# A change to a kernel

A Trainium2 kernel in raw Bass. Each change is traced through the code before it is run; then its result is given, and at the end why.

## The inputs

From the reference program:

~~~python
D_MODEL = 1024
BATCH = 1
SEQ = 256
DEPTH = 2
HEAD_DIM = 64
ATT_HEADS = (D_MODEL // 2) // HEAD_DIM
ATT_WIDTH = ATT_HEADS * HEAD_DIM
DILATED_BRANCHES = ((128, 1), (512, 4), (2048, 16))
ATT_BLOCK = 128
CONV_WIDTH = D_MODEL // 4
CONV_K = 3
GLA_HEADS = 4
GLA_VAL_WIDTH = D_MODEL // 4
GLA_KEY_WIDTH = GLA_VAL_WIDTH // 2
GLA_DV = GLA_VAL_WIDTH // GLA_HEADS
GLA_DK = GLA_KEY_WIDTH // GLA_HEADS
GLA_GATE_RANK = 16
GLA_GATE_TAU = 16.0
GLA_CHUNK = 32
MIX_WIDTH = ATT_WIDTH + CONV_WIDTH + GLA_VAL_WIDTH
IN_WIDTHS = (ATT_WIDTH, ATT_WIDTH, ATT_WIDTH,
             CONV_WIDTH, CONV_WIDTH, CONV_WIDTH,
             GLA_KEY_WIDTH, GLA_KEY_WIDTH,
             GLA_VAL_WIDTH, GLA_VAL_WIDTH,
             GLA_GATE_RANK)
IN_TOTAL = sum(IN_WIDTHS)
D_FF_DENSE = 2816
N_EXPERTS = 8
TOP_K = 2
D_FF_EXPERT = 3584
ROPE_THETA = 10000.0
EPS = 1e-6
NEG = -1e30
kernel_name = "hybrid_dilated_conv_gla_moe_trunk"
_drawn_inputs = setup_inputs
def setup_inputs(seed: int = 0) -> dict:
    key = jax.random.key(seed)
    ks = jax.random.split(key, 20)
    n_dense = (DEPTH + 1) // 2
    n_moe = DEPTH // 2
    nrm = jax.random.normal
    f32 = jnp.float32
    return {
        "x": nrm(ks[0], (BATCH, SEQ, D_MODEL), f32),
        "mix_norm": 1.0 + 0.02 * nrm(ks[1], (DEPTH, D_MODEL), f32),
        "w_in": nrm(ks[2], (DEPTH, D_MODEL, IN_TOTAL), f32) * D_MODEL ** -0.5,
        "w_gate_lr": nrm(ks[3], (DEPTH, GLA_GATE_RANK, GLA_KEY_WIDTH), f32) * GLA_GATE_RANK ** -0.5,
        "b_gate_lr": 0.1 * nrm(ks[4], (DEPTH, GLA_KEY_WIDTH), f32),
        "conv_w": nrm(ks[5], (DEPTH, CONV_K, CONV_WIDTH), f32) * CONV_K ** -0.5,
        "gla_norm": 1.0 + 0.02 * nrm(ks[6], (DEPTH, GLA_VAL_WIDTH), f32),
        "w_out": nrm(ks[7], (DEPTH, MIX_WIDTH, D_MODEL), f32) * MIX_WIDTH ** -0.5,
        "ffn_norm": 1.0 + 0.02 * nrm(ks[8], (DEPTH, D_MODEL), f32),
        "dense_w_gate": nrm(ks[9], (n_dense, D_MODEL, D_FF_DENSE), f32) * D_MODEL ** -0.5,
        "dense_w_up": nrm(ks[10], (n_dense, D_MODEL, D_FF_DENSE), f32) * D_MODEL ** -0.5,
        "dense_w_down": nrm(ks[11], (n_dense, D_FF_DENSE, D_MODEL), f32) * D_FF_DENSE ** -0.5,
        "router": nrm(ks[12], (n_moe, D_MODEL, N_EXPERTS), f32) * D_MODEL ** -0.5,
        "exp_w_gate": nrm(ks[13], (n_moe, N_EXPERTS, D_MODEL, D_FF_EXPERT), f32) * D_MODEL ** -0.5,
        "exp_w_up": nrm(ks[14], (n_moe, N_EXPERTS, D_MODEL, D_FF_EXPERT), f32) * D_MODEL ** -0.5,
        "exp_w_down": nrm(ks[15], (n_moe, N_EXPERTS, D_FF_EXPERT, D_MODEL), f32) * D_FF_EXPERT ** -0.5,
        "final_norm": 1.0 + 0.02 * nrm(ks[16], (D_MODEL,), f32),
    }
def setup_inputs(seed=0):
    import zlib
    import numpy as np
    out = dict(_drawn_inputs(seed))
    spreads = {}
    factors = {'gla_norm': 3.219, 'final_norm': 2.866}
    for name, (base, spread) in spreads.items():
        noise = np.random.default_rng([zlib.crc32(name.encode()), seed]).standard_normal(out[name].shape)
        drawn = base * np.exp(spread * noise) if base else spread * noise
        out[name] = __import__('jax').numpy.asarray(drawn.astype(out[name].dtype))
    for name, factor in factors.items():
        out[name] = (out[name] * factor).astype(out[name].dtype)
    return out
~~~

## The kernel

This version passes the check below. Parts that the changes do not touch are left out, as marked.

~~~python
from contextlib import ExitStack
import numpy as np
import concourse.bass as bass
from concourse import mybir
F32 = mybir.dt.float32
F32R = mybir.dt.float32r
I32 = mybir.dt.int32
U32 = mybir.dt.uint32
U8 = mybir.dt.uint8
ALU = mybir.AluOpType
ACT = mybir.ActivationFunctionType
AX_X = mybir.AxisListType.X
P = 128
D = 1024
SEQ = 256
TT = SEQ // P
KT = D // P
DEPTH = 2
EPS = 1e-6
NEG = -1e30
HEADS = 8
HD = 64
BRANCHES = ((128, 1), (512, 4), (2048, 16))
ROPE_THETA = 10000.0
GH = 4
GK = 32
GV = 64
TAU = 16.0
RANK = 16
F_DENSE = 2816
N_EXP = 8
F_EXP = 3584
FB = 256
UNIT = 2048
RAW = 6
SPLIT = 3
HOMES = SPLIT + 1
MIX_UNITS = 16
DENSE_BLOCKS = F_DENSE // FB
EXP_BLOCKS = F_EXP // FB
DENSE_UNITS = 3 * DENSE_BLOCKS
EXP_UNITS = 3 * EXP_BLOCKS
PAIRS = EXP_BLOCKS // 2
BASE_MIX = (0, MIX_UNITS + DENSE_UNITS)
BASE_DENSE = MIX_UNITS
BASE_MOE = 2 * MIX_UNITS + DENSE_UNITS
LAST = EXP_BLOCKS - 1
EXP_LAPS = EXP_UNITS // RAW
END_UNIT = BASE_MIX[1] - 1
ALL_UNITS = BASE_MOE + N_EXP * EXP_UNITS
HEAVY = 5
# ... lines 52 to 58 stand in the diff
BY_BEGIN = sorted(range(N_EXP), key=BEGIN.__getitem__)
BY_END = sorted(range(N_EXP), key=END.__getitem__)
GATHER_NO = {p: n for n, p in enumerate(BY_BEGIN)}
RETURN_NO = {p: n for n, p in enumerate(BY_END)}
GATHER_AT = {BEGIN[p]: p for p in range(1, N_EXP)}
RETURN_AT = {END[p] + 1: p for p in range(N_EXP - 1)}
FOLDED = [2 * sum(p >= HEAVY for p, _ in ORDER[:i]) for i in range(STEPS + 1)]
assert len(ORDER) == STEPS and BY_END[-1] == N_EXP - 1 and BY_BEGIN[0] == 0
assert DENSE_BLOCKS % 2 == 1 and EXP_BLOCKS % 2 == 0 and EXP_UNITS % RAW == 0
LEVEL_GROUPS = ((0,), (1, 2, 3, 4), (5, 6, 7, 8))
GROUP_OF = {n: g for g, levels in enumerate(LEVEL_GROUPS) for n in levels}
LEVEL_AT = {n: P * levels.index(n) for levels in LEVEL_GROUPS for n in levels}
RSQRT_BITS = float(0x5F3759DF)
RS_K = -(0.5 ** (1.0 / 3.0))
LEVELS = (128, 64, 32, 16, 8, 4, 2, 1)
C_ID, C_TRI, C_ONES, C_STRI, C_IOTA = 0, 128, 256, 384, 512
C_LNC = 640
C_ROPE = C_LNC + 3 * P
C_E8 = C_ROPE + 2 * TT * HD
C_TOK = C_E8 + 8
C_KEY = C_TOK + TT
C_FOLD = C_KEY + N_EXP
C_ALL = C_FOLD + LIGHT_ROWS
NO_ROW = HEAVY * P + (N_EXP - 1 - HEAVY) * LIGHT_ROWS
ROWS = NO_ROW + P
def shape_constants():
    c = np.zeros((P, C_ALL), np.float32)
    i = np.arange(P)
    c[:, C_ID:C_ID + P] = np.eye(P)
    c[:, C_TRI:C_TRI + P] = i[:, None] <= i[None, :]
    c[:, C_ONES:C_ONES + P] = 1.0
    c[:, C_STRI:C_STRI + P] = i[:, None] < i[None, :]
    c[:, C_IOTA:C_IOTA + P] = i[None, :]
    t = np.arange(SEQ)
    diff = t[:, None] - t[None, :]
    count = np.zeros((SEQ, SEQ))
    for window, step in BRANCHES:
        count += (diff >= 0) & (diff % step == 0) & (diff // step <= window // step)
    lnc = np.where(count > 0, np.log(np.maximum(count, 1)), NEG)
    c[:, C_LNC:C_LNC + P] = -lnc[:P, :P]
    c[:, C_LNC + P:C_LNC + 3 * P] = -lnc[P:]
    inv = (1.0 / (np.float32(ROPE_THETA) ** (np.arange(0, HD, 2, dtype=np.float32) / np.float32(HD)))).astype(np.float32)
    ang = (t.astype(np.float32)[:, None] * inv[None, :]).astype(np.float32).astype(np.float64)
    cos = np.concatenate([np.cos(ang), np.cos(ang)], 1)
    sin = np.concatenate([-np.sin(ang), np.sin(ang)], 1)
    rope = np.stack([cos, sin])
    c[:, C_ROPE:C_E8] = rope.reshape(2, TT, P, HD).transpose(2, 0, 1, 3).reshape(P, -1)
    c[:, C_E8:C_E8 + 8] = np.arange(8)
    c[:, C_TOK:C_TOK + TT] = i[:, None] + P * np.arange(TT)
    c[:, C_KEY:C_KEY + N_EXP] = np.arange(N_EXP)[::-1] + 1e5 * (np.arange(N_EXP) == 0)
    c[:, C_FOLD:C_ALL] = i[:, None] % LIGHT_ROWS == np.arange(LIGHT_ROWS)
    m = np.zeros((P, len(LEVELS), P), np.float32)
    for n, half in enumerate(LEVELS[1:]):
        second = i[i % (2 * half) >= half]
        allowed = (i[:, None] // (2 * half) == second[None, :] // (2 * half)) & (i[:, None] % (2 * half) < half)
        m[:, n] = np.concatenate([allowed, allowed], 1)
    m[:, -1] = np.eye(P)
    return c, m
def build(nc, x, stream, w_z, w_gate, conv_w, gla_gain, gains, router, gain_t, consts, masks, out):
    with ExitStack() as ctx:
        def sb(name, shape, dt=F32):
            return ctx.enter_context(nc.sbuf_tensor(name, shape, dt))
        def sem(name):
            return ctx.enter_context(nc.semaphore(name))
        ps = ctx.enter_context(nc.psum_tensor("ps", [P, 8, 512], F32))
# ... lines 124 to 235 left out
        spare = work[:, :].rearrange("p (t d) -> p t d", t=TT)
        hg = (raw[:, 4, 0:512], raw[:, 4, 512:1024])
        row8 = small[:, 148:164].rearrange("p (t e) -> p t e", t=TT)
        fits = small[:, 164:180].rearrange("p (t e) -> p t e", t=TT)
        row_f = small[:, 180:184].rearrange("p (t e) -> p t e", t=TT)
        lg = small[:, 0:16].rearrange("p (t e) -> p t e", t=TT)
        mx8 = small[:, 16:32].rearrange("p (t e) -> p t e", t=TT)
        ixf = small[:, 32:36].rearrange("p (t e) -> p t e", t=TT)
        tops = small[:, 36:68].rearrange("p (n t e) -> p n t e", n=2, t=TT)
        top1, top2 = tops[:, 0], tops[:, 1]
        chosen = small[:, 68:84].rearrange("p (t e) -> p t e", t=TT)
        comb = small[:, 84:100].rearrange("p (t e) -> p t e", t=TT)
        slot = small[:, 100:116].rearrange("p (t e) -> p t e", t=TT)
        tw = small[:, 116:124].rearrange("p (t e) -> p t e", t=TT)
        flag = small[:, 124:132]
        cum = small[:, 132:140]
        sel = small[:, 140:148]
        key = small[:, 192:200]
        pos = small[:, 200:208]
        shift = small[:, 208:216]
        base_f = small[:, 216:224]
        total = small[:, 224:232]
        row_at = small[:, 232:240]
        beats = small[:, 256:320].rearrange("p (e f) -> p e f", e=N_EXP)
        at_pos = small[:, 320:384].rearrange("p (q e) -> p q e", q=N_EXP)
        picked = small[:, 384:512].rearrange("p (t q e) -> p t q e", t=TT, q=N_EXP)
        slot_far = small[:, 512:528].rearrange("p (t e) -> p t e", t=TT)
        slot_pos = small[:, 528:544].rearrange("p (t q) -> p t q", t=TT)
        comb_pos = small[:, 544:560].rearrange("p (t q) -> p t q", t=TT)
        in_x0, in_x1, in_gain0, in_ident, in_cst, in_mask, in_small, in_gain, in_wz = (
            sem(n) for n in ("in_x0", "in_x1", "in_gain0", "in_ident", "in_cst", "in_mask", "in_small", "in_gain", "in_wz"))
        first_in, first_hi, first_lo = sem("first_in"), sem("first_hi"), sem("first_lo")
        gain_ps = sem("gain_ps")
        landed = [sem(f"landed{i}") for i in range(RAW)]
        hi_done, lo_done, unit_used = sem("hi_done"), sem("lo_done"), sem("unit_used")
        dve_chain, act_chain, pool_chain = sem("dve_chain"), sem("act_chain"), sem("pool_chain")
        sq_act, hn_done, hnT_ps, hnT_hi, hnT_lo = (sem(n) for n in ("sq_act", "hn_done", "hnT_ps", "hnT_hi", "hnT_lo"))
        gain_used, first_tile, res_done = sem("gain_used"), sem("first_tile"), sem("res_done")
        wz_h, wz_l, zT_ps, zT_cp, zl_ps = (sem(n) for n in ("wz_h", "wz_l", "zT_ps", "zT_cp", "zl_ps"))
        zlog_done, loga_done, b_ps, b_cp = (sem(n) for n in ("zlog_done", "loga_done", "b_ps", "b_cp"))
        rope_mul, rope_add, qT_ps, kT_ps, qT_cp, kT_cp = (sem(n) for n in ("rope_mul", "rope_add", "qT_ps", "kT_ps", "qT_cp", "kT_cp"))
        v_cp, f_cp, t_cp = sem("v_cp"), sem("f_cp"), sem("t_cp")
        s_ps, s_max, s_exp, pT_ps, pT_cp, att_ps, att_norm, att_T, att_hi, att_lo = (
            sem(n) for n in ("s_ps", "s_max", "s_exp", "pT_ps", "pT_cp", "att_ps", "att_norm", "att_T", "att_hi", "att_lo"))
        conv_u, conv_g, conv_out, conv_hi, conv_lo = (sem(n) for n in ("conv_u", "conv_g", "conv_out", "conv_hi", "conv_lo"))
        dec_sub, dec_exp, qe_done, ke_done, lv_ps, lv_cp, o_ps, o_sq, o_done, oT_ps, oT_hi, oT_lo = (
            sem(n) for n in ("dec_sub", "dec_exp", "qe_done", "ke_done", "lv_ps", "lv_cp", "o_ps", "o_sq", "o_done",
                             "oT_ps", "oT_hi", "oT_lo"))
        class FfnSems:
            def __init__(self, name):
                self.gu_first = sem(f"{name}_gu_first")
                self.silu = sem(f"{name}_silu")
                self.mul = sem(f"{name}_mul")
                self.aT_ps = sem(f"{name}_aT_ps")
                self.aT_hi = sem(f"{name}_aT_hi")
                self.aT_lo = sem(f"{name}_aT_lo")
        fd, fm = FfnSems("dense"), FfnSems("moe")
        rt_g, rt_h, rt_l, lg_ps, lg_exp_in, lg_exp, chosen_done, pos_ps, total_ps, route_done, tok_h, tok_l = (
            sem(n) for n in ("rt_g", "rt_h", "rt_l", "lg_ps", "lg_exp_in", "lg_exp", "chosen_done", "pos_ps", "total_ps", "route_done", "tok_h", "tok_l"))
        place_done, dense_root = sem("place_done"), sem("dense_root")
        half_aT_ps, half_aT_hi, half_aT_lo = sem("half_aT_ps"), sem("half_aT_hi"), sem("half_aT_lo")
        half_tile, row_gain, row_root, row_ready = sem("half_tile"), sem("row_gain"), sem("row_root"), sem("row_ready")
        disp_done, ga_ps, ga_act, ga_dve, gaT_ps, ga_hi, ga_lo, slot_ps, slot_cp, y_hi, y_lo = (
            sem(n) for n in ("disp_done", "ga_ps", "ga_act", "ga_dve", "gaT_ps", "ga_hi", "ga_lo", "slot_ps", "slot_cp", "y_hi", "y_lo"))
        sc_ps, sc_add = sem("sc_ps"), sem("sc_add")
# ... lines 301 to 306 stand in the diff
        spare_w_hi, spare_w_lo = sem("spare_w_hi"), sem("spare_w_lo")
        def load_unit(sp, n, d=0, row=None):
            if n >= RAW:
                sp.wait_ge(lo_done, d * RAW + (n - RAW + 1))
            row = d * RAW + n if row is None else row
            src = stream[row] if isinstance(row, int) else stream[bass.ds(row, 1)].rearrange("a p c -> (a p) c")
            sp.dma_start(raw[:, n % RAW, :], src).then_inc(landed[n % RAW], 16)
        def home(n, part):
            if n == END_UNIT or BASE_MOE <= n < ALL_UNITS and (n - BASE_MOE) % HOMES == SPLIT:
                return spare_w[:, part, :]
            if BASE_MOE <= n < ALL_UNITS:
                return (w_hi, w_lo)[part][:, (BASE_MOE - 1 + (n - BASE_MOE) % HOMES) % SPLIT, :]
            return (w_hi, w_lo)[part][:, (n - (n > END_UNIT)) % SPLIT, :]
        def hi_unit(act, n, d=0):
            act.wait_ge(landed[n % RAW], (d + (n // RAW + 1)) * 16)
            if END_UNIT < n <= END_UNIT + SPLIT:
                act.wait_ge(unit_used, n - SPLIT)
            elif BASE_MOE + SPLIT <= n < ALL_UNITS:
                act.wait_ge(unit_used, n - HOMES + 1)
            elif n >= SPLIT and n != END_UNIT:
                act.wait_ge(unit_used, d * RAW + (n - SPLIT + 1))
            nc.scalar.activation(home(n, 0), raw[:, n % RAW, :], ACT.Copy).then_inc(hi_done, 1)
        def lo_unit(dve, n, d=0):
            dve.wait_ge(hi_done, d * RAW + (n + 1))
            nc.vector.tensor_tensor(home(n, 1), raw[:, n % RAW, :], home(n, 0).bitcast(F32),
                                    ALU.subtract).then_inc(lo_done, 1)
        PASSES = ((0, 0), (1, 0), (0, 1))
        def w(n, part, a, b):
            return home(n, part)[:, a:b]
        def used(eng, n, d=0):
            eng.wait_ge(unit_used, d * RAW + n)
        block = ctx.enter_context(nc.Block())
        @block.sync
        def _(sp):
            sp.dma_start(h[:, 0, :], x[0, 0:P, :]).then_inc(in_x0, 16)
            sp.dma_start(raw[:, 0, 0:UNIT // 2], stream[0, :, 0:UNIT // 2]).then_inc(first_in, 16)
            sp.dma_start(raw[:, 0, UNIT // 2:UNIT], stream[0, :, UNIT // 2:UNIT]).then_inc(landed[0], 16)
            load_unit(sp, 1)
            sp.dma_start(h[:, 1, :], x[0, P:2 * P, :]).then_inc(in_x1, 16)
            load_unit(sp, 2)
            sp.dma_start(cst[:, P:C_ALL], consts[:, P:C_ALL]).then_inc(in_cst, 16)
            for n in range(3, RAW):
                load_unit(sp, n)
            for n in range(RAW, MIX_UNITS):
                load_unit(sp, n)
            with sp.Fori(0, DENSE_UNITS // RAW) as i:
                for j in range(RAW):
                    load_unit(sp, BASE_DENSE + j, i)
            for n in range(BASE_MIX[1] - DENSE_UNITS % RAW, BASE_MOE):
                load_unit(sp, n)
            firsts, pair, downs = (0, 1, 3, 4), (6, 7, 9, 10, 2, 5), (2, 5)
            for j, at in enumerate(firsts):
                load_unit(sp, BASE_MOE + j, row=BASE_MOE + at)
            base = {0: BASE_MOE}
            for i, (p, j) in enumerate(ORDER):
                n = BASE_MOE + 4 + 6 * i
                if i + 4 in GATHER_AT:
                    if len(base) == 1:
                        sp.wait_ge(order_done, 1)
                    q = GATHER_AT[i + 4]
                    base[q] = sp.value_load(base_i[0:1, q:q + 1], min_val=0, max_val=ALL_UNITS - EXP_UNITS)
                if i + 1 < STEPS:
                    q, jq = ORDER[i + 1]
                    for a, at in enumerate(firsts):
                        load_unit(sp, n + a, row=base[q] + (RAW * jq + at))
# ... lines 372 to 388 left out
            with sp.If(n_over > 0):
                with sp.Fori(0, n_over) as k:
# ... lines 391 to 394 left out
                    with sp.Fori(0, PAIRS - 1) as i:
# ... lines 396 to 405 left out
        def _(pool):
# ... lines 407 to 477 left out
            for i in range(STEPS):
                if i + 4 in GATHER_AT:
                    gather(GATHER_AT[i + 4])
                if i in RETURN_AT:
                    p = RETURN_AT[i]
                    pool.wait_ge(y_done, RETURN_NO[p] + 1)
                    if p < HEAVY:
                        pool.dma_start(outs[p * P:(p + 1) * P, :], y_sb).then_inc(y_out, 16)
                    else:
                        lights_out += 1
                        at = HEAVY * P + (p - HEAVY) * LIGHT_ROWS
# ... lines 489 to 503 left out
        def _(act):
# ... lines 505 to 631 left out
                    copy(mixT_hi[:, 6 + f, :], ps[:, 5 + f, 0:SEQ], gg[:, L, f:f + 1]).then_inc(oT_hi, 1)
            def ffn_block(S, tiles, B, par, n, d=0):
                for t in range(tiles):
                    s = t if tiles == 2 else par
                    if t < tiles - 1:
                        act.wait_ge(S.gu_first, B + 1)
                    else:
                        used(act, n, d)
                    nc.scalar.activation(gate_x[:, s, :], ps[:, 4 + s, 0:FB], ACT.Silu,
                                         scale=rs[:, t:t + 1] if tiles == 2 else 1.0).then_inc(S.silu, 1)
            def last_block(n):
                for t in range(TT):
                    if t == 0:
                        act.wait_ge(fd.gu_first, DENSE_BLOCKS)
                    else:
                        used(act, n)
                    nc.scalar.activation(gate_x[:, t, :], ps[:, 4 + t, 0:FB], ACT.Silu, scale=rs[:, t:t + 1]).then_inc(fd.silu, 1)
                    if t == 1:
                        hi_unit(act, END_UNIT + 2)
                    act.wait_ge(half_aT_ps, t + 1)
                    copy(end_aT_hi[:, t, :, :], ps[:, 6, t * FB:(t + 1) * FB].rearrange("p (f q) -> p f q", f=2)).then_inc(half_aT_hi, 1)
            def ffn_aT(S, tiles, B, par):
                act.wait_ge(S.aT_ps, B + 1)
                if tiles == 2:
                    copy(aT_hi[:, :, :, :], ps[:, 6 + par, :].rearrange("p (t f q) -> p t f q", t=2, f=2)).then_inc(S.aT_hi, 1)
                else:
                    copy(aT_hi[:, par, :, :], ps[:, 6 + par, 0:FB].rearrange("p (f q) -> p f q", f=2)).then_inc(S.aT_hi, 1)
            def gathered(k):
                act.wait_ge(ga_ps, k + 1)
                copy(gath[:, 0, :], ps[:, 2, :]).then_inc(ga_act, 1)
            def gather_hi(e, q, bank=2):
                for g in range(2):
                    act.wait_ge(gaT_ps, e * 2 + (g + 1))
                    copy(xT_hi[:, 4 * g:4 * g + 4, q * P:(q + 1) * P],
                         ps[:, bank + g, :].rearrange("p (k s) -> p k s", k=4)).then_inc(ga_hi, 1)
            def gather_hi_heavy(p, g):
                q = p % 2
                act.wait_ge(gaT_ps, GATHER_NO[p] * 2 + (g + 1))
                copy(xT_hi[:, 4 * g:4 * g + 4, q * P:(q + 1) * P],
                     ps[:, 4, :].rearrange("p (k s) -> p k s", k=4)).then_inc(ga_hi, 1)
            def gather_hi_light(p):
                act.wait_ge(gaT_ps, GATHER_NO[p] * 2 + 2)
                copy(xc[:, (p - HEAVY) % 2, :, 0:LIGHT_ROWS], ps[:, 4, :].rearrange("p (k s) -> p k s", k=KT)).then_inc(ga_hi, 2)
            def y_copy(p, n):
                a = 0 if p < HEAVY else 2
                used(act, n)
                if RETURN_NO[p]:
                    act.wait_ge(y_out, 16 * RETURN_NO[p])
                copy(y_sb, ps[:, a:a + 2, :].rearrange("p a d -> p (a d)")).then_inc(y_done, 1)
            def pair_copy(par, n):
                used(act, n)
                copy(g_sb[:, par, :], ps[:, 4 + par, :]).then_inc(pair_copied, 1)
            def light_silu(B, a, count):
                act.wait_ge(fm.aT_ps, B + a + count)
                nc.scalar.activation(gate_y[:, a:a + count, :], ps[:, 6 + a:6 + a + count, 0:P], ACT.Silu).then_inc(fm.silu, count)
            def light_hi(B, a, count):
                act.wait_ge(fm.mul, B + a + count)
                copy(aT_hi[:, a:a + count, :, 0:LIGHT_ROWS],
                     act_y[:, a:a + count, :].rearrange("p b (f s) -> p b f s", f=2)).then_inc(fm.aT_hi, count)
            def expert_out(k, n, d):
                used(act, n, d)
                act.wait_ge(slot_cp, 3 * (k + 2))
                copy(ys_hi[:, :], ps[:, 0:2, :].rearrange("p a d -> p (a d)"), w_slot[:, 0:1]).then_inc(y_hi, 1)
            def step(i):
# ... lines 696 to 710 stand in the diff
                    ffn_block(fm, 1, B + 2, 0, m + 2)
                hi_unit(act, m + 5)
                if i in RETURN_AT:
                    y_copy(RETURN_AT[i], m)
                hi_unit(act, m + 6)
                if next_light:
                    pair_copy(1, m + 4)
                else:
                    ffn_block(fm, 1, B + 3, 1, m + 4)
                for early in (2, 3):
                    if i + early in GATHER_AT and GATHER_AT[i + early] < HEAVY:
                        gather_hi_heavy(GATHER_AT[i + early], 3 - early)
                if i + 3 in GATHER_AT and GATHER_AT[i + 3] >= HEAVY:
                    gather_hi_light(GATHER_AT[i + 3])
                hi_unit(act, m + 7)
                if ends:
                    light_silu(B + 2, 0, 1)
                else:
                    hi_unit(act, m + 8)
                if ends:
                    light_hi(B + 2, 0, 1)
                    light_silu(B + 2, 1, 1)
                    light_hi(B + 2, 1, 1)
            def over_expert(e, d):
                for p in range(PAIRS - 1):
                    B, m = e * EXP_BLOCKS + 2 * p, ALL_UNITS + 4 + 6 * p
                    ends = p == PAIRS - 2
                    hi_unit(act, m + 2, d)
                    ffn_aT(fm, 1, B, 0)
                    ffn_aT(fm, 1, B + 1, 1)
                    hi_unit(act, m + 3, d)
                    ffn_block(fm, 1, B + 2, 0, m + 2, d)
                    hi_unit(act, m + 4, d)
                    hi_unit(act, m + 5, d)
                    ffn_block(fm, 1, B + 3, 1, m + 4, d)
                    hi_unit(act, m + 6, d)
                    if ends:
                        ffn_aT(fm, 1, B + 2, 0)
                    hi_unit(act, m + 7, d)
                    if ends:
                        ffn_aT(fm, 1, B + 3, 1)
            def first_pair():
                n = BASE_MOE
                hi_unit(act, n + 3)
                hi_unit(act, n + 4)
                ffn_block(fm, 1, 0, 0, n + 2)
                hi_unit(act, n + 5)
                hi_unit(act, n + 6)
                ffn_block(fm, 1, 1, 1, n + 4)
            def over_first(e, d):
                n, B = ALL_UNITS, e * EXP_BLOCKS
                hi_unit(act, n + 3, d)
                ffn_block(fm, 1, B, 0, n + 2, d)
                hi_unit(act, n + 4, d)
                hi_unit(act, n + 5, d)
                ffn_block(fm, 1, B + 1, 1, n + 4, d)
            mixer(0)
            n0 = BASE_DENSE
            hi_unit(act, n0)
            normed_hi(1, 0)
            squares(1, 0)
            hi_unit(act, n0 + 1)
            hi_unit(act, n0 + 2)
            normed_hi(1, 1)
# ... lines 775 to 819 left out
            for i in range(STEPS - 1):
                if i == END[HEAVY - 1]:
# ... lines 822 to 853 left out
        def _(dve):
# ... lines 855 to 938 left out
            def norm_first():
# ... lines 940 to 949 left out
                lo_unit(dve, 1)
# ... lines 951 to 965 left out
            def mixer(L):
                n0 = BASE_MIX[L]
                split = lambda j: lo_unit(dve, n0 + j)
# ... lines 969 to 1108 left out
                    nc.vector.scalar_tensor_tensor(out=mixT_lo[:, 6 + f, :], in0=ps[:, 5 + f, 0:SEQ],
                                                   scalar=gg[:, L, f:f + 1], in1=mixT_hi[:, 6 + f, :].bitcast(F32),
                                                   op0=ALU.mult, op1=ALU.subtract).then_inc(oT_lo, 1)
            def ffn_block(S, tiles, B, par, n, d=0):
                for t in range(tiles):
                    s = t if tiles == 2 else par
                    dve.wait_ge(S.silu, B * tiles + (t + 1))
                    if tiles == 2:
                        scaled_up(t).then_inc(S.mul, 1)
                    else:
                        nc.vector.tensor_tensor(act_x[:, s, :], gate_x[:, s, :], ps[:, 4 + s, FB:2 * FB], ALU.mult).then_inc(S.mul, 1)
            def scaled_up(t):
                return nc.vector.scalar_tensor_tensor(out=act_x[:, t, :], in0=ps[:, 4 + t, FB:2 * FB], scalar=rs[:, t:t + 1],
                                                      in1=gate_x[:, t, :], op0=ALU.mult, op1=ALU.mult)
            def last_block():
                for t in range(TT):
                    dve.wait_ge(fd.silu, (DENSE_BLOCKS - 1) * TT + t + 1)
                    scaled_up(t).then_inc(fd.mul, 1)
                    lo_unit(dve, END_UNIT + 1 + t)
                    dve.wait_ge(half_aT_hi, t + 1)
                    nc.vector.tensor_tensor(end_aT_lo[:, t, :, :], ps[:, 6, t * FB:(t + 1) * FB].rearrange("p (f q) -> p f q", f=2),
                                            end_aT_hi[:, t, :, :].bitcast(F32), ALU.subtract).then_inc(half_aT_lo, 1)
            def ffn_aT(S, tiles, B, par):
                dve.wait_ge(S.aT_hi, B + 1)
                if tiles == 2:
                    dst, hi = aT_lo[:, :, :, :], aT_hi[:, :, :, :]
                    src = ps[:, 6 + par, :].rearrange("p (t f q) -> p t f q", t=2, f=2)
                else:
                    dst, hi = aT_lo[:, par, :, :], aT_hi[:, par, :, :]
                    src = ps[:, 6 + par, 0:FB].rearrange("p (f q) -> p f q", f=2)
                nc.vector.tensor_tensor(dst, src, hi.bitcast(F32), ALU.subtract).then_inc(S.aT_lo, 1)
            def dispatch(p):
                for t in range(TT):
                    s = slot_pos[:, t, p:p + 1]
                    if p < HEAVY:
                        ins = nc.vector.tensor_scalar(disp[:, t, :], iota, 0.0, s, ALU.add, ALU.is_equal)
                    else:
                        ins = nc.vector.tensor_scalar(disp[:, t, :].rearrange("p (b s) -> p b s", b=2), iota_twice, 0.0, s, ALU.add, ALU.is_equal)
                ins.then_inc(disp_done, 1)
            def dispatch_over(e):
                for t in range(TT):
                    ins = nc.vector.tensor_scalar(disp[:, t, :], iota, float(P), slot_far[:, t, bass.ds(e, 1)], ALU.add, ALU.is_equal)
                ins.then_inc(disp_done, 1)
            def token_ids(p):
                dve.wait_ge(id_ps, GATHER_NO[p])
                nc.vector.tensor_copy(tok_i[:, p:p + 1], ps[:, 4, 0:1]).then_inc(id_cp, 1)
            def gather_lo_heavy(p, g):
                q = p % 2
                dve.wait_ge(ga_hi, GATHER_NO[p] * 2 + (g + 1))
                hi = xT_hi[:, 4 * g:4 * g + 4, q * P:(q + 1) * P].bitcast(F32)
                nc.vector.tensor_tensor(xT_lo[:, 4 * g:4 * g + 4, q * P:(q + 1) * P], ps[:, 4, :].rearrange("p (k s) -> p k s", k=4), hi,
                                        ALU.subtract).then_inc(ga_lo, 1)
            def gather_lo_light(p):
                dve.wait_ge(ga_hi, GATHER_NO[p] * 2 + 2)
                both = xc[:, (p - HEAVY) % 2, :, :]
                nc.vector.tensor_tensor(both[:, :, LIGHT_ROWS:P], ps[:, 4, :].rearrange("p (k s) -> p k s", k=KT),
                                        both[:, :, 0:LIGHT_ROWS].bitcast(F32), ALU.subtract).then_inc(ga_lo, 2)
            def light_mul(B, a, count):
                dve.wait_ge(fm.silu, B + a + count)
                nc.vector.tensor_tensor(act_y[:, a:a + count, :], gate_y[:, a:a + count, :], ps[:, 6 + a:6 + a + count, P:2 * P],
                                        ALU.mult).then_inc(fm.mul, count)
            def light_lo(B, a, count):
                dve.wait_ge(fm.aT_hi, B + a + count)
                nc.vector.tensor_tensor(aT_hi[:, a:a + count, :, LIGHT_ROWS:P],
                                        act_y[:, a:a + count, :].rearrange("p b (f s) -> p b f s", f=2),
# ... lines 1174 to 1181 stand in the diff
            def gather_lo(e, q, halves=(0, 1), bank=2):
                for g in halves:
                    dve.wait_ge(ga_hi, e * 2 + (g + 1))
                    nc.vector.tensor_tensor(xT_lo[:, 4 * g:4 * g + 4, q * P:(q + 1) * P],
                                            ps[:, bank + g, :].rearrange("p (k s) -> p k s", k=4),
                                            xT_hi[:, 4 * g:4 * g + 4, q * P:(q + 1) * P].bitcast(F32),
                                            ALU.subtract).then_inc(ga_lo, 1)
            def last_slots():
                dve.wait_ge(slot_ps, 1)
                nc.vector.tensor_copy(slotT[:, :], ps[:, 4, 0:SEQ]).then_inc(slot_cp, 2)
                nc.vector.tensor_copy(w_slot[:, :], ps[:, 4, SEQ:SEQ + 1]).then_inc(slot_cp, 1)
            def slots(k):
                dve.wait_ge(slot_ps, k + 2)
                nc.vector.tensor_copy(slotT[:, :], ps[:, 2, 0:SEQ]).then_inc(slot_cp, 2)
                dve.wait_ge(y_hi, k + 1)
                nc.vector.tensor_copy(w_slot[:, :], ps[:, 3, 0:1]).then_inc(slot_cp, 1)
            def expert_out(k):
                dve.wait_ge(y_hi, k + 2)
                nc.vector.scalar_tensor_tensor(out=ys_lo[:, :], in0=ps[:, 0:2, :].rearrange("p a d -> p (a d)"),
                                               scalar=w_slot[:, 0:1], in1=ys_hi[:, :].bitcast(F32), op0=ALU.mult,
                                               op1=ALU.subtract).then_inc(y_lo, 1)
            def scatter_add(k, t):
                dve.wait_ge(sc_ps, k * 2 + (t + 3))
                for half in range(2):
                    ins = nc.vector.tensor_tensor(h[:, t, half * 512:(half + 1) * 512], h[:, t, half * 512:(half + 1) * 512],
                                                  ps[:, 2 + half, :], ALU.add)
                ins.then_inc(sc_add, 1)
            def step(i):
# ... lines 1210 to 1231 stand in the diff
                    ffn_block(fm, 1, B + 3, 1, m + 4)
                if i == 0:
                    ranks()
# ... lines 1235 to 1243 stand in the diff
                for early in (2, 3):
                    if i + early in GATHER_AT and GATHER_AT[i + early] < HEAVY:
                        gather_lo_heavy(GATHER_AT[i + early], 3 - early)
                if i + 3 in GATHER_AT and GATHER_AT[i + 3] >= HEAVY:
                    gather_lo_light(GATHER_AT[i + 3])
                if i == STEPS - 4:
                    last_slots()
                if ends:
                    light_mul(B + 2, 0, 1)
                else:
                    lo_unit(dve, m + 8)
                if ends:
                    light_lo(B + 2, 0, 1)
                    light_mul(B + 2, 1, 1)
                    light_lo(B + 2, 1, 1)
            def over_expert(e, d, k):
                for p in range(PAIRS - 1):
                    B, m = e * EXP_BLOCKS + 2 * p, ALL_UNITS + 4 + 6 * p
                    ends = p == PAIRS - 2
                    lo_unit(dve, m + 2, d)
                    ffn_aT(fm, 1, B, 0)
                    ffn_aT(fm, 1, B + 1, 1)
                    lo_unit(dve, m + 3, d)
                    ffn_block(fm, 1, B + 2, 0, m + 2, d)
                    lo_unit(dve, m + 4, d)
                    lo_unit(dve, m + 5, d)
                    ffn_block(fm, 1, B + 3, 1, m + 4, d)
                    if p == 2:
                        slots(k)
                    lo_unit(dve, m + 6, d)
                    if ends:
                        ffn_aT(fm, 1, B + 2, 0)
                    lo_unit(dve, m + 7, d)
                    if ends:
                        ffn_aT(fm, 1, B + 3, 1)
            def first_pair():
                n = BASE_MOE
                lo_unit(dve, n + 3)
                lo_unit(dve, n + 4)
                ffn_block(fm, 1, 0, 0, n + 2)
                lo_unit(dve, n + 5)
                lo_unit(dve, n + 6)
                ffn_block(fm, 1, 1, 1, n + 4)
            def over_first(e, d):
                n, B = ALL_UNITS, e * EXP_BLOCKS
                lo_unit(dve, n + 3, d)
                ffn_block(fm, 1, B, 0, n + 2, d)
                lo_unit(dve, n + 4, d)
                lo_unit(dve, n + 5, d)
                ffn_block(fm, 1, B + 1, 1, n + 4, d)
            mixer(0)
            n0 = BASE_DENSE
            residual_gain(1, 0, n0)
            lo_unit(dve, n0)
            normed_lo(1, 0)
            lo_unit(dve, n0 + 1)
            residual_gain(1, 1, n0)
            gain_free(1)
            normed_lo(1, 1)
            dve.wait_ge(sq_act, 4)
            roots()
            dve.sem_inc(dense_root, 1)
            lo_unit(dve, n0 + 2)
            ffn_block(fd, 2, 0, 0, n0 + 2)
            lo_unit(dve, n0 + 3)
            with dve.Fori(0, (DENSE_BLOCKS - 1) // 2 - 1) as i:
                for p in range(2):
                    B = i * 2 + p
                    m = n0 + 4 + 3 * p
                    lo_unit(dve, m, i)
                    ffn_aT(fd, 2, B, p)
                    lo_unit(dve, m + 1, i)
                    ffn_block(fd, 2, B + 1, 0, m, i)
                    lo_unit(dve, m + 2, i)
            m = END_UNIT - 4
            lo_unit(dve, m)
            ffn_aT(fd, 2, DENSE_BLOCKS - 3, 0)
            lo_unit(dve, m + 1)
            ffn_block(fd, 2, DENSE_BLOCKS - 2, 0, m)
            lo_unit(dve, m + 2)
            lo_unit(dve, m + 3)
            lo_unit(dve, END_UNIT)
# ... lines 1326 to 1363 left out
            def ranks():
# ... lines 1365 to 1369 left out
                nc.vector.tensor_scalar(shift[:, :], pos[:, :], float(HEAVY), float(P - LIGHT_ROWS), ALU.is_ge, ALU.mult)
# ... lines 1371 to 1373 left out
                link(nc.vector.tensor_scalar(row_at[:, :], pos[:, :], -float(HEAVY), 0.0, ALU.add, ALU.max))
# ... lines 1375 to 1432 left out
            lo_unit(dve, BASE_MOE + 2)
            weights()
            first_pair()
            for i in range(STEPS - 1):
                if i == END[HEAVY - 1]:
# ... lines 1438 to 1465 left out
            with dve.If(n_over > 0):
# ... lines 1467 to 1470 left out
                with dve.Fori(0, n_over) as k:
# ... lines 1472 to 1476 left out
                    lo_unit(dve, ALL_UNITS, d)
                    lo_unit(dve, ALL_UNITS + 1, d)
                    gathered(k)
                    gather_lo(e, 0)
                    lo_unit(dve, ALL_UNITS + 2, d)
# ... lines 1482 to 1495 left out
        def _(pe):
# ... lines 1497 to 1652 left out
            def mixer(L):
# ... lines 1654 to 1705 left out
                def run(count):
                    for _ in range(count):
                        next(pieces)
# ... lines 1709 to 1773 left out
            def some(pieces, count):
                for _ in range(count):
                    next(pieces)
# ... lines 1777 to 1886 left out
            def expert_end(n):
                unit_ready(n)
                pe.wait_ge(fm.aT_lo, 2 * STEPS)
# ... lines 1890 to 1906 left out
            def light_gate_up(p, par, n, r=None):
                for half in range(2):
# ... lines 1909 to 1911 left out
                    for kk in range(4):
                        k = 4 * half + kk
                        for wp in range(2):
                            last = nc.tensor.matmul(ps[:, 4 + par, :], xc[:, (p - HEAVY) % 2, k, :],
# ... lines 1916 to 1935 left out
            def step(S, tiles, B, p, n, d, first, then_down=True):
                gu = gate_up(S, tiles, B + 1, 1 - p, n, d)
                next(gu)
# ... lines 1939 to 2005 left out
            def bank_4_free(p, B, i):
                if p < HEAVY:
# ... lines 2008 to 2010 left out
            def bank_4_read(i):
                if i + 4 in GATHER_AT:
                    pe.wait_ge(id_cp, GATHER_NO[GATHER_AT[i + 4]])
                for early in (2, 3):
                    if i + early in GATHER_AT and GATHER_AT[i + early] < HEAVY:
                        pe.wait_ge(ga_lo, GATHER_NO[GATHER_AT[i + early]] * 2 + (4 - early))
                if i + 3 in GATHER_AT and GATHER_AT[i + 3] >= HEAVY:
                    pe.wait_ge(ga_lo, GATHER_NO[GATHER_AT[i + 3]] * 2 + 2)
                if i == STEPS - 4:
                    pe.wait_ge(slot_cp, 3)
            def expert_step(i):
# ... lines 2022 to 2025 left out
                if q < HEAVY:
                    gu = gate_up(fm, 1, B + 2, 0, m, 0, wait_mul=p < HEAVY, slots_of=r, q=q % 2)
                if i == 0:
                    next(gu)
                if p < HEAVY:
# ... lines 2031 to 2036 left out
                if q < HEAVY:
                    whole(gu)
                    whole(gate_up(fm, 1, B + 3, 1, m + 2, 0, wait_mul=p < HEAVY, q=q % 2))
# ... lines 2040 to 2045 left out
                for early in (2, 3):
                    if i + early in GATHER_AT and GATHER_AT[i + early] < HEAVY:
                        bank_4_free(q, B + 2, i + 1)
                        gather_T_heavy(GATHER_AT[i + early], 3 - early)
                if i + 3 in GATHER_AT and GATHER_AT[i + 3] >= HEAVY:
                    bank_4_free(q, B + 2, i + 1)
                    gather_T_light(GATHER_AT[i + 3])
                if i == STEPS - 4:
                    bank_4_free(q, B + 2, i + 1)
                    last_slots()
                if j == 0 and p not in (0, HEAVY):
                    pe.wait_ge(y_done, RETURN_NO[p - 1] + 1)
                final = j == PAIRS - 1
                if p < HEAVY:
                    down(fm, 1, B, 0, m + 4, 0, j == 0, False)
                    down(fm, 1, B + 1, 1, m + 5, 0, False, final)
                else:
                    light_down(B, 0, m + 4, j == 0, False)
                    if i == STEPS - 2:
                        fold(FOLDED[i] + 3, 0)
                    light_down(B + 1, 1, m + 5, False, final)
                    if i == STEPS - 2:
                        fold(FOLDED[i] + 4, 1)
            def over_expert(e, col, d):
                for p in range(PAIRS):
                    B, m = e * EXP_BLOCKS + 2 * p, ALL_UNITS + 4 + 6 * p
                    if p == PAIRS - 1:
# ... lines 2073 to 2076 left out
                    if p == 0:
                        next(gu)
# ... lines 2079 to 2085 left out
                    if p == PAIRS - 2:
                        act_T(fm, 1, B + 2, 0)
                    down(fm, 1, B + 1, 1, m + 5, d, False, False)
                    if p == PAIRS - 2:
# ... lines 2090 to 2117 left out
            for i in range(STEPS - 1):
                if i == END[HEAVY - 1]:
# ... lines 2120 to 2122 left out
            light_down(2 * STEPS - 2, 0, ALL_UNITS - 2, False, False)
# ... lines 2124 to 2191 left out
~~~

## The check

Each version is built for the chip and then run in the instruction-level simulator with its race detector on. The run must end, and the outputs must be finite and agree with the reference within bounds. A version can fail by a data race, a semaphore race, a deadlock, NaN or inf, wrong values, a read of memory that it has not written, or a refusal by the build. The simulator fills memory that was never written with NaN and refuses most reads of bytes that still belong to an earlier tile.

## Change 1, to the kernel above

~~~diff
--- before.py
+++ after.py
@@ -52,7 +52,10 @@
 LIGHT_ROWS = P // 2
 STEPS = N_EXP * PAIRS
 def step_order():
-    return [(p, j) for p in range(N_EXP) for j in range(PAIRS)]
+    heavy = ((p, j) for p in range(HEAVY) for j in range(PAIRS))
+    light = ((p, j) for p in range(HEAVY, N_EXP) for j in range(PAIRS))
+    return [next(heavy if turn == "h" else light) for turn in TURNS]
+TURNS = "hhhhhhhhhhlhlhhlhlhhlhlhhlhlhlhhlhlhhlhhlhlhlhhlhhlhllll"
 ORDER = step_order()
 BEGIN = [ORDER.index((p, 0)) - 1 for p in range(N_EXP)]
 END = [ORDER.index((p, PAIRS - 1)) for p in range(N_EXP)]
@@ -301,6 +304,7 @@
         tok_out, none_set, none_out, id_ps, id_cp, ga_in, y_done, y_out, row_done, fin_in = (
             sem(n) for n in ("tok_out", "none_set", "none_out", "id_ps", "id_cp", "ga_in", "y_done", "y_out", "row_done", "fin_in"))
         end_half, end_hi, end_lo, end_ps, over_done = (sem(n) for n in ("end_half", "end_hi", "end_lo", "end_ps", "over_done"))
+        top_added = sem("top_added")
         half_out, order_done, pair_copied = sem("half_out"), sem("order_done"), sem("pair_copied")
         fin_dve, fin_act, hg_dve, hg_pool, root_done, out_sem = (
             sem(n) for n in ("fin_dve", "fin_act", "hg_dve", "hg_pool", "root_done", "out_sem"))
@@ -696,15 +700,15 @@
                 B, m = 2 * i, BASE_MOE + 4 + 6 * i
                 is_light, next_light = ORDER[i][0] >= HEAVY, ORDER[i + 1][0] >= HEAVY
                 ends = i == STEPS - 2
+                hi_unit(act, m + 3)
                 if is_light:
                     light_silu(B, 0, 2)
                 else:
                     ffn_aT(fm, 1, B, 0)
                     ffn_aT(fm, 1, B + 1, 1)
-                hi_unit(act, m + 3)
+                hi_unit(act, m + 4)
                 if is_light:
                     light_hi(B, 0, 2)
-                hi_unit(act, m + 4)
                 if next_light:
                     pair_copy(0, m + 2)
                 else:
@@ -1174,8 +1178,10 @@
                                         aT_hi[:, a:a + count, :, 0:LIGHT_ROWS].bitcast(F32), ALU.subtract).then_inc(fm.aT_lo, count)
             def combine(t, n):
                 dve.wait_ge(fin_in, 64)
+                if n == 1:
+                    dve.wait_ge(top_added, t + 1)
                 nc.vector.scalar_tensor_tensor(out=h[:, t, :], in0=fin[t][n], scalar=tw[:, t, 2 + n:3 + n], in1=h[:, t, :],
-                                               op0=ALU.mult, op1=ALU.add)
+                                               op0=ALU.mult, op1=ALU.add).then_inc(top_added, 1)
             def gathered(k):
                 dve.wait_ge(ga_ps, k + 1)
                 nc.vector.tensor_copy(gath[:, 1, :], ps[:, 3, :]).then_inc(ga_dve, 1)
@@ -1210,22 +1216,22 @@
                 B, m = 2 * i, BASE_MOE + 4 + 6 * i
                 is_light, next_light = ORDER[i][0] >= HEAVY, ORDER[i + 1][0] >= HEAVY
                 ends = i == STEPS - 2
+                lo_unit(dve, m + 3)
                 if is_light:
                     light_mul(B, 0, 2)
                 else:
                     ffn_aT(fm, 1, B, 0)
                     ffn_aT(fm, 1, B + 1, 1)
-                lo_unit(dve, m + 3)
+                lo_unit(dve, m + 4)
                 if is_light:
                     light_lo(B, 0, 2)
-                lo_unit(dve, m + 4)
                 if not next_light:
                     ffn_block(fm, 1, B + 2, 0, m + 2)
                 if i + 5 in GATHER_AT:
                     dispatch(GATHER_AT[i + 5])
                 if i == STEPS - 2:
-                    combine(0, 1)
-                    combine(1, 1)
+                    combine(0, 0)
+                    combine(1, 0)
                 lo_unit(dve, m + 5)
                 lo_unit(dve, m + 6)
                 if not next_light:
@@ -1235,9 +1241,9 @@
                     crowded()
                 if i == 1:
                     rows()
-                if i == STEPS - 3:
-                    combine(0, 0)
-                    combine(1, 0)
+                if i == STEPS - 2:
+                    combine(0, 1)
+                    combine(1, 1)
                 lo_unit(dve, m + 7)
                 if i + 4 in GATHER_AT:
                     token_ids(GATHER_AT[i + 4])
~~~

### Trace

1. The diff, in order.
- `step_order` interleaves heavy and light experts by `TURNS`, moving every table made from `ORDER`.
- New semaphore `top_added`.
- ACT `step`: `hi_unit(m + 3)` goes before silu/`ffn_aT`, `hi_unit(m + 4)` before `light_hi`.
- DVE `combine`: an increment, and a wait when `n == 1`.
- DVE `step`: `lo_unit` moves alike. `combine(·, 0)` goes from step 53 to 54, `combine(·, 1)` later within 54.

2. Does `TURNS` fit? PAIRS = 7, STEPS = 56. Its groups are 10+5+5+5+7+5+3+7+3+2+4 = 56 letters, with 21 l and 35 h. Neither generator runs dry. Heavy experts start at 0, 7, 18, 30, 41 and end at 6, 16, 28, 39, 51. Light ones start at 10, 27, 44 and end at 25, 42, 55. BY_END closes with 7, so the asserts hold. GATHER_AT keys are 6, 9, 17, 26, 29, 40, 43; RETURN_AT keys are 7, 17, 26, 29, 40, 43, 52. All are distinct.

3. Can two gathers collide in bank 4 or `disp`? Closest keys: 26 and 29. Expert 6 has dispatch at 21, ids at 22, light transpose at 23. Expert 3 has dispatch at 24, ids at 25, heavy halves at 26 and 27. For 6 and 9: dispatch 1, ids 2, halves 3 and 4; then dispatch 4, ids 5, transpose 6. For 40 and 43: halves 37 and 38, dispatch 38, ids 39, transpose 40. `token_ids` waits `id_ps >= GATHER_NO[p]`, so the earlier id matmul has finished with `disp` before the next dispatch.

4. Are `xT_hi` and `xc` overwritten while read? Expert 2 fills q=0 at 14 and 15; expert 0's last gate/up is step 5. Expert 3 fills q=1 at 26 and 27; expert 1's last is 15. Expert 4 fills at 37 and 38; expert 2's last is 27. Light expert 7 fills `xc[0]` at 40; expert 5's last read is 24. These writes follow `gaT_ps`, behind the old reads on PE.

5. Are outputs copied before their banks restart? PE waits `y_done >= RETURN_NO[p-1] + 1`: expert 1 at step 7 wants 1, expert 2 at step 18 wants 2, expert 6 at 27 wants 3, expert 3 at 30 wants 4, expert 4 at 41 wants 5, expert 7 at 44 wants 6. The copies fall at 7, 17, 26, 29, 40, 43, with matching RETURN_NO. Heavy uses banks 0-1 and light 2-3, so interleaving keeps the sums apart. Copies share `y_sb`, guarded by `y_out >= 16 * RETURN_NO[p]`.

6. Do the block counters stay ordered? In a light step followed by heavy, ACT emits silu for B and B+1, then `ffn_block` for B+2; DVE does likewise with `mul`. In heavy followed by light, the light increments come one step later. Both orders keep silu, mul, aT_hi and aT_lo monotone by block. Should `gate_y` alias `gate_x`, `light_hi` has waited for mul, and the later heavy silu follows it on ACT, so that reuse is ordered.

7. Can the earlier unit splits deadlock? `hi_unit(m+3)` wants `unit_used >= m`, meaning the previous step's downs. These need aT_lo and units m-2, m-1, all produced in the previous step by ACT and DVE. `hi_unit(m+4)` wants m+1, so gate/up must use unit m, ready since the previous step. Its bank 4 was released by mul or `pair_copied` there, or, where ids, gather transposes or `last_slots` used it, by the counts that `bank_4_read` waits for. `light_hi` is needed by `light_lo` and the downs. Some PE fold lines are left out, but nothing printed makes unit m depend on `light_hi`. DVE follows the same order: lo 3, mul, lo 4, light_lo. Slot reuse stays `n - HOMES + 1`.

8. Is `top_added` sound? One in-order engine increments it: (0,0) gives 1, (1,0) gives 2. Then (0,1) waits 1 and (1,1) waits 2. The Trainium skill's Vector page warns that a same-engine read after write needs a semaphore; these waits supply it for `h`. Later readers follow `lo_unit(m+7)`, whose completion feeds PE before the last downs.

9. Is `fin` ready? Expert 4 ends at 51 and returns at 52; combines wait `fin_in >= 64` at 54. Expert 7 is excluded from RETURN_AT. Its `last_slots` at 52 comes after the last heavy gate/up at 50. The pool lines filling `fin`, and the bodies at `END[HEAVY - 1]` (now 51), are left out, as are storage aliases; these remain the uncertainty.

10. No fault follows from the printed lines. The riskiest new access is a heavy gate/up into banks 4 and 5 straight after a light pair. `pair_copied` must guard it; ACT increments that after the bank read, though its fold-side wait is left out. The back-to-back update of `h` is closed by `dve.wait_ge(top_added, t + 1)`. The forecast is a pass, with residual risk in unseen aliases.

Verdict before the run: it passes the check (chance of passing: 77 in 100).

### Result

The version passed the check. It also gave the right result on a Trainium2 chip.

## Why change 1 passed

A near version failed with a data race:

~~~text
RaceCondition: Single-core race (core 0)
READ(h) without proper synchronization with prior op WRITE(h) which is DVE instruction #1005, but this READ is only synchronized with DVE instructions through #1002.
Prior Instruction I-7273 : DVE TensorScalarPtr wait:S[fin_in]>=64 out=[dt.float32@h_set:[[2048, 128], [1, 1024]]] in=[dt.float32@work_set+1024:[[2048, 128], [1, 1024]], dt.float32@small_set+118:[[2048, 128], [1, 1]], dt.float32@h_set:[[2048, 128], [1, 1024]]] op0=AluOpType.mult reverse0=False op1=AluOpType.add reverse1=False apply_transpose=False is_tensor_scalar_addr=False is_scalar_tensor_tensor=True is_tensor_tensor_scan=False negate_second_output=False 
[cut]
~~~

From that version to this one:

~~~diff
--- before.py
+++ after.py
@@ -305,4 +305,5 @@
             sem(n) for n in ("tok_out", "none_set", "none_out", "id_ps", "id_cp", "ga_in", "y_done", "y_out", "row_done", "fin_in"))
         end_half, end_hi, end_lo, end_ps, over_done = (sem(n) for n in ("end_half", "end_hi", "end_lo", "end_ps", "over_done"))
+        top_added = sem("top_added")
         half_out, order_done, pair_copied = sem("half_out"), sem("order_done"), sem("pair_copied")
         fin_dve, fin_act, hg_dve, hg_pool, root_done, out_sem = (
@@ -1178,6 +1179,8 @@
             def combine(t, n):
                 dve.wait_ge(fin_in, 64)
+                if n == 1:
+                    dve.wait_ge(top_added, t + 1)
                 nc.vector.scalar_tensor_tensor(out=h[:, t, :], in0=fin[t][n], scalar=tw[:, t, 2 + n:3 + n], in1=h[:, t, :],
-                                               op0=ALU.mult, op1=ALU.add)
+                                               op0=ALU.mult, op1=ALU.add).then_inc(top_added, 1)
             def gathered(k):
                 dve.wait_ge(ga_ps, k + 1)
~~~

The riskiest place is `h`, updated twice per tile by `combine`. With STEPS = 56, both terms now run at step 54: `combine(0, 0)`, `combine(1, 0)`, `lo_unit(dve, m + 5)`, `lo_unit(dve, m + 6)`, `combine(0, 1)`, `combine(1, 1)`. The increment raises `top_added` to 1 and 2, and `dve.wait_ge(top_added, t + 1)` makes the second terms wait for exactly those values.

The near version lacks these lines. Its message names a prior write with scalar `small_set+118`; `tw` starts at 116 and `2 + n` adds 2, so this is `combine(0, 0)`. The cut reader is likely `combine(0, 1)`. The two `lo_unit` waits on `hi_done` do not prove that write finished.

The old kernel ran the first terms at step 53. At step 54 `light_mul` incremented `fm.mul`, ACT's `light_hi` waited for it, and DVE's `light_lo` waited for `fm.aT_hi`. That round trip covered the earlier writes before `combine(·, 1)`. In the new order it precedes them.

The rule for this pair comes from the message; the Vector engine page adds that AWS's compiler treats a same-engine read after write as needing a semaphore.

The trace in hindsight. The forecast was right. Step 8 decided it: increments 1 and 2, waits 1 and 2. Recounting the turns, gather and return steps, `y_done` values and unit waits confirms steps 2 to 7. Step 10 is false in "back-to-back update of `h`": between `combine(0, 0)` and `combine(0, 1)` stand three DVE instructions, `combine(1, 0)` and two `lo_unit`. Step 8's claim about later readers of `h`, and the doubts in steps 9 and 10 on `fin`, the fold and storage aliases, rested on left-out lines. The simulator and chip results settle those for this version only on the inputs and paths that were run. The near version has no chip result shown.

To carry over. When two read-modify-writes of one tile on VectorE are moved closer together, check that a semaphore wait between them covers the first write's completion. Waits on another engine's progress do not count by themselves; they do if that progress depended on the completion of this write or of a later compute instruction of the same engine, as on `light_mul` in the old kernel.
